# A change to a kernel

A Trainium2 kernel in Tile for eight cores. Each change is traced through the code before it is run; then its result is given, and at the end why.

## The inputs

From the reference program:

~~~python
D_MODEL = 1024
BATCH = 1
SEQ = 512
DEPTH = 2
HEAD_DIM = 64
MIX_WIDTH = D_MODEL
FOURIER_WIDTH = MIX_WIDTH // 2
N_HEADS = (MIX_WIDTH - FOURIER_WIDTH) // HEAD_DIM
N_KV_HEADS = 2
KV_GROUP = N_HEADS // N_KV_HEADS
WINDOW = 128
BLOCK = 128
ROPE_THETA = 10000.0
D_FF = 2816
CONV_WIDTH = 3
EPS = 1e-6
Q_COLS = N_HEADS * HEAD_DIM
KV_COLS = N_KV_HEADS * HEAD_DIM
IN_COLS = FOURIER_WIDTH + Q_COLS + 2 * KV_COLS
kernel_name = "hybrid_fourier_swa_convffn_encoder"
_drawn_inputs = setup_float32
def setup_float32(seed: int = 0) -> dict:
    key = jax.random.key(0)
    ks = jax.random.split(key, 16)
    f32 = jnp.float32
    res_scale = (2.0 * DEPTH) ** -0.5
    def nrm(k, shape, scale):
        return jax.random.normal(k, shape, f32) * scale
    return {
        "x": nrm(ks[0], (BATCH, SEQ, D_MODEL), 1.0),
        "norm1": 1.0 + nrm(ks[1], (DEPTH, D_MODEL), 0.02),
        "w_in": nrm(ks[2], (DEPTH, D_MODEL, IN_COLS), D_MODEL ** -0.5),
        "w_fourier": nrm(ks[3], (DEPTH, FOURIER_WIDTH, FOURIER_WIDTH), FOURIER_WIDTH ** -0.5),
        "b_fourier": nrm(ks[4], (DEPTH, FOURIER_WIDTH), 0.02),
        "q_norm": 1.0 + nrm(ks[5], (DEPTH, HEAD_DIM), 0.02),
        "k_norm": 1.0 + nrm(ks[6], (DEPTH, HEAD_DIM), 0.02),
        "sink": nrm(ks[7], (DEPTH, N_HEADS), 0.5),
        "g_fourier_out": 1.0 + nrm(ks[8], (DEPTH, FOURIER_WIDTH), 0.02),
        "g_attn_out": 1.0 + nrm(ks[9], (DEPTH, Q_COLS), 0.02),
        "w_o": nrm(ks[10], (DEPTH, MIX_WIDTH, D_MODEL), MIX_WIDTH ** -0.5 * res_scale),
        "norm2": 1.0 + nrm(ks[11], (DEPTH, D_MODEL), 0.02),
        "w_up": nrm(ks[12], (DEPTH, D_MODEL, 2 * D_FF), D_MODEL ** -0.5),
        "conv_w": nrm(ks[13], (DEPTH, CONV_WIDTH, 2 * D_FF), CONV_WIDTH ** -0.5),
        "conv_b": nrm(ks[14], (DEPTH, 2 * D_FF), 0.02),
        "w_down": nrm(ks[15], (DEPTH, D_FF, D_MODEL), D_FF ** -0.5 * res_scale),
    }
def setup_float32(seed=0):
    import zlib
    import numpy as np
    out = dict(_drawn_inputs(seed))
    spreads = {}
    factors = {'norm1': 3.169,
     'b_fourier': 3.3,
     'q_norm': 6.724,
     'k_norm': 7.362,
     'sink': 8.0,
     'g_fourier_out': 6.714,
     'g_attn_out': 5.834,
     'norm2': 5.515,
     'conv_b': 5.217}
    for name, (base, spread) in spreads.items():
        noise = np.random.default_rng([zlib.crc32(name.encode()), seed]).standard_normal(out[name].shape)
        drawn = base * np.exp(spread * noise) if base else spread * noise
        out[name] = __import__('jax').numpy.asarray(drawn.astype(out[name].dtype))
    for name, factor in factors.items():
        out[name] = (out[name] * factor).astype(out[name].dtype)
    return out
def setup_inputs():
    return {k: jnp.asarray(v).astype(jnp.bfloat16) for k, v in setup_float32(0).items()}
~~~

## The kernel

This version passes the check below. Lines that stand in the diff are not repeated here, as marked.

~~~python
import numpy as np
import ml_dtypes
import concourse.bass as bass
from concourse import mybir
# ... lines 5 to 10 stand in the diff
GROUPS = [list(range(8))]
NEG = -60000.0
def input_shard_spec():
    return {"w_down": (None, ALL, None)}
def _tok(r, f):
    return 32 * r + f if f < 32 else 256 + 32 * r + (f - 32)
def _consts():
    bf = ml_dtypes.bfloat16
    n = 512
    own = np.array([[_tok(r, f) for f in range(64)] for r in range(8)])
    gtok = np.array([[[_tok(r, 4 * p + g) for g in range(4)] for p in range(16)] for r in range(8)]).reshape(128, 4)
    idx = np.arange(n)
    ang = 2.0 * np.pi * ((idx[:, None] * idx[None, :]) % n) / n
    C = np.cos(ang) / np.sqrt(n)
    S = np.sin(ang) / np.sqrt(n)
    dft = np.stack([C, -S], 0).reshape(2, 4, 128, n).transpose(2, 0, 1, 3)
    seq = np.zeros((8, 128, 4, 2, 64), np.float32)
    for r in range(8):
        seq[r, :, :, 0, :] = C[gtok][:, :, own[r]]
        seq[r, :, :, 1, :] = S[gtok][:, :, own[r]]
    d = 64
    inv = 1.0 / (10000.0 ** (np.arange(0, d, 2, dtype=np.float32) / d))
    a = own[:, None, :].astype(np.float32) * inv[None, :, None]
    cos = np.cos(a)
    sin = np.sin(a)
    cos64 = np.concatenate([cos, cos], 1)
    sin64 = np.concatenate([-sin, sin], 1)
    rope = np.stack([np.concatenate([cos64, cos64], 1), np.concatenate([sin64, sin64], 1)], 2)
    natural = own.reshape(-1)
    maskT = np.where(np.abs(own[:, :, None] - natural[None, None, :]) <= 128, 0.0, NEG)
    perm = np.zeros((128, 128))
    for i in range(128):
        j = i + 32 if (i % 64) < 32 else i - 32
        perm[j, i] = 1.0
    blk = np.zeros((128, 128))
# ... lines 46 to 65 stand in the diff
    K = {k: nc.inline_tensor(v, name="cst_" + k) for k, v in _consts().items()}
    out = outs[0]
    pid = nc.sync.partition_id()
    from contextlib import ExitStack
    with ExitStack() as st:
        cp = st.enter_context(tc.sbuf_pool(name="const", bufs=1))
        wp = st.enter_context(tc.sbuf_pool(name="wts", bufs=1))
        ap = st.enter_context(tc.sbuf_pool(name="act", bufs=1))
        tp = st.enter_context(tc.sbuf_pool(name="tmp", bufs=1))
        tq = st.enter_context(tc.sbuf_pool(name="tmp2", bufs=2))
        ps = st.enter_context(tc.psum_pool(name="ps", bufs=2))
# ... lines 77 to 125 stand in the diff
                    in_=ins["w_o"][l, 512 + 256 * hh:768 + 256 * hh, :].rearrange("(i d) c -> d i c", d=64))
        def load_ffn(l):
            wu_ = ins["w_up"][l].rearrange("(k p) f -> p k f", p=128)
            for gv in range(2):
                dma(out=W[l]["up"][:, :, gv, :], in_=wu_[:, :, bass.ds(pid * 352 + 2816 * gv, 352)])
# ... lines 131 to 225 stand in the diff
            s = next(semi)
            inc = cc.remote_dma_broadcast_einops(dst, src, remote_sem=s, **kw)
# ... lines 228 to 283 stand in the diff
                    nc.tensor.matmul(psz[:, c, :], uvg[l][:, g, 128 * c:128 * c + 128], seq[:, g, :],
                                     start=(g == 0), stop=(g == 3))
            zt = tp.tile([128, 4, 128], BF, name="zt")
            nc.scalar.copy(zt[:], psz[:])
            psf = psum([128, 4, 64], F32, "b")
            for m in range(4):
                for c in range(4):
                    for cs in range(2):
                        nc.tensor.matmul(psf[:, m, :], dft[:, cs, c, 128 * m:128 * m + 128],
                                         zt[:, c, 64 * cs:64 * cs + 64], start=(c == 0 and cs == 0),
                                         stop=(c == 3 and cs == 1))
            fb = tp.tile([128, 4, 64], BF, name="fb")
# ... lines 296 to 305 stand in the diff
                for c in range(4):
                    nc.tensor.matmul(pso[:, m, :], w["of"][:, c, 128 * m:128 * m + 128], yfn[:, c, :],
                                     start=(c == 0), stop=(c == 3))
            xf = ap.tile([128, 8, 64], F32, name="xf")
            nc.vector.tensor_tensor(xf[:], xT[:], pso[:], ALU.add)
            mx = tp.tile([128, 4], F32, name="mx")
            mb = tp.tile([128, 4], BF, name="mb")
            D = tp.tile([128, 4, 128], BF, name="D")
            for hh in range(2):
# ... lines 315 to 321 stand in the diff
            nc.vector.tensor_tensor(D[:], eye.unsqueeze(1).to_broadcast([128, 4, 128]),
# ... lines 323 to 354 stand in the diff
                for c in range(4):
                    nc.tensor.matmul(pso[:, m, :], w["oa"][:, c, 128 * m:128 * m + 128], yan[:, c, :],
                                     start=(c == 0), stop=(c == 3))
# ... lines 358 to 365 stand in the diff
            for j in range(3):
                sz = 128 if j < 2 else 96
                cv = []
                for gv in range(2):
                    pu = psum([128, 512])
# ... lines 371 to 383 stand in the diff
                nc.scalar.activation(sg[0:sz, :], cv[0][0:sz, :], ACTF.Silu)
# ... lines 385 to 390 stand in the diff
                    sz = 128 if j < 2 else 96
                    nc.tensor.matmul(pd[:], w["dn"][0:sz, j, 128 * m:128 * m + 128], acts[j][0:sz, :],
                                     start=(j == 0), stop=(j == 2))
                dst = dp[l][:].rearrange("p s m (h f) -> p m h s f", h=2)[:, m]
                src = pd[:].rearrange("p (h s f) -> p h s f", h=2, s=8)
                if m % 2:
                    nc.vector.tensor_copy(dst, src)
                else:
                    nc.scalar.copy(dst, src)
            bcast(dg[l][:], dp[l][:].rearrange("p s m f -> p s (m f)"), rearrange="R p S c -> S p R c")
            px = psum([128, 512])
            for r in range(8):
                nc.tensor.matmul(px[:], eye, dg[l][:, r, :], start=(r == 0), stop=(r == 7))
            xT = ap.tile([128, 8, 64], F32, name=f"xT{l + 1}")
            nc.vector.tensor_tensor(xT[:], x2[:], px[:].rearrange("p (a b) -> p a b", a=8), ALU.add)
        xb = ap.tile([128, 8, 64], BF, name="xb")
        nc.vector.tensor_copy(xb[:], xT[:])
        po = psum([64, 1024], BF)
        for k in range(8):
            nc.tensor.transpose(po[:, 128 * k:128 * k + 128], xb[:, k, :], eye)
        ob = ap.tile([64, 1024], BF, name="ob")
        nc.vector.tensor_copy(ob[:], po[:])
        bcast(og, ob[:], repeat="R p (a c) -> S (a p) R c", sizes={"a": 2})
        for h in range(2):
            for a in range(2):
                nc.sync.dma_start(out=out[0, 256 * h:256 * h + 256, 512 * a:512 * a + 512].rearrange("(r f) c -> f r c", f=32),
                                  in_=og[64 * a + 32 * h:64 * a + 32 * h + 32, :, :])
~~~

## The check

Each version is built for the chip and then run in the instruction-level simulator with its race detector on. The run must end, and the outputs must be finite and agree with the reference within bounds. A version can fail by a data race, a semaphore race, a deadlock, NaN or inf, wrong values, a read of memory that it has not written, or a refusal by the build. The simulator fills memory that was never written with NaN and refuses most reads of bytes that still belong to an earlier tile. Tile gives a tile its slot at its first write; tiles of one tag take their slots in the order in which the code first writes them, while other ready work may be reordered; a deadlock over slots is found when the kernel is built.

## Change 1, to the kernel above

~~~diff
--- before.py
+++ after.py
@@ -5,6 +5,7 @@
 BF = mybir.dt.bfloat16
 HF = mybir.dt.float16
 F32 = mybir.dt.float32
+I32 = mybir.dt.int32
 ACTF = mybir.ActivationFunctionType
 ALU = mybir.AluOpType
 ALL = ("core_a", "core_b", "hbm")
@@ -46,20 +47,34 @@
     blk[:64, :64] = 1.0 / 64
     blk[64:, 64:] = 1.0 / 64
     eye = np.eye(128)
-    E0 = np.zeros((128, 128))
-    E0[:, 64:] = 1.0
-    E1 = np.zeros((128, 128))
-    E1[:, :64] = 1.0
-    mats = np.stack([eye, perm, blk, np.full((128, 128), 1.0), np.full((128, 128), 1.0 / 1024),
-                     np.full((128, 128), 1.0 / 512), E0, E1], 1)
-    irep = 60000.0 * np.tile(np.eye(64), (1, 4))
+    dup = np.zeros((128, 128))
+    swp = np.zeros((128, 128))
+    epsm = np.zeros((128, 128), np.float32)
+    hi = np.float32(ml_dtypes.bfloat16(1e-6))
+    epsm[0, :] = hi
+    epsm[1, :] = 1e-6 - hi
+    for i in range(128):
+        dup[i % 64, i] = 1.0
+        swp[(i % 64 + 32) % 64, i] = 1.0
+    mats = np.stack([eye, np.full((128, 128), 1.0 / 1024), epsm, perm, blk, np.full((128, 128), 1.0),
+                     np.full((128, 128), 1.0 / 512), dup, swp], 1)
+    sel = np.zeros((128, 5, 128), np.float32)
+    bck = np.zeros((128, 5, 128), np.float32)
+    for j in range(5):
+        for hh in range(2):
+            sel[64 * hh:64 * hh + 64, j, 2 * j + hh] = 1.0 / 64
+            bck[2 * j + hh, j, 64 * hh:64 * hh + 64] = 1.0
+    irep = np.zeros((128, 2, 256), np.float32)
+    irep[64:, 0] = 60000.0 * np.tile(np.eye(64), (1, 4))
+    irep[:64, 1] = irep[64:, 0]
     return {
         "dft": dft.reshape(128, -1).astype(bf),
         "seq": seq.reshape(8 * 128, 512).astype(bf),
         "rope": rope.reshape(8 * 128, 128).astype(np.float32),
         "maskT": maskT.reshape(8 * 64, 512).astype(np.float16),
         "mats": mats.reshape(128, -1).astype(bf),
-        "irep": irep.astype(np.float16),
+        "irep": irep.reshape(128, -1).astype(np.float16),
+        "selb": np.concatenate([sel, bck], 1).reshape(128, -1).astype(np.float16),
     }
 def kernel(tc, ins, outs):
     nc = tc.nc
@@ -77,49 +92,41 @@
         def ct(shape, dt, name):
             return cp.tile(shape, dt, name=name)
         dma = nc.sync.dma_start
+        mats = ct([128, 9, 128], BF, "mats")
+        md = K["mats"][:, :].rearrange("p (a b) -> p a b", b=128)
+        nc.scalar.dma_start(out=mats[:, 0:3, :], in_=md[:, 0:3, :])
+        eye, one1k, epsm, perm, blk64, one1, one512, dupm, swpm = [mats[:, i, :] for i in range(9)]
+        prow1 = ct([16, 128], BF, "prow1")
+        nc.scalar.dma_start(out=prow1[:], in_=ins["norm1"][:, :].rearrange("l (k p) -> (l k) p", p=128))
         xr = ct([64, 1024], BF, "xr")
         x2d = ins["x"][0]
         for h in range(2):
             dma(out=xr[32 * h:32 * h + 32, :], in_=x2d[bass.ds(pid * 32 + 256 * h, 32), :])
-        mats = ct([128, 8, 128], BF, "mats")
-        dma(out=mats[:].rearrange("p a b -> p (a b)"), in_=K["mats"][:, :])
-        eye, perm, blk64, one1, one1k, one512, E0, E1 = [mats[:, i, :] for i in range(8)]
         prow = ct([128, 128], BF, "prow")
-        nc.vector.memset(prow[:], 0.0)
-        dma(out=prow[0:16, :], in_=ins["norm1"][:, :].rearrange("l (k p) -> (l k) p", p=128))
-        dma(out=prow[16:32, :], in_=ins["norm2"][:, :].rearrange("l (k p) -> (l k) p", p=128))
-        dma(out=prow[32:40, :], in_=ins["g_fourier_out"][:, :].rearrange("l (k p) -> (l k) p", p=128))
-        for l in range(2):
-            for hh in range(2):
-                dma(out=prow[40 + 4 * l:44 + 4 * l, 64 * hh:64 * hh + 64],
-                    in_=ins["g_attn_out"][l, 256 * hh:256 * hh + 256].rearrange("(i d) -> i d", d=64))
-        for l in range(2):
-            for qi, nm in enumerate(("q_norm", "k_norm")):
-                r0 = 48 + l * 4 + qi * 2
-                src = ins[nm][l:l + 1, :]
-                for hh in range(2):
-                    dma(out=prow[r0:r0 + 1, 64 * hh:64 * hh + 64], in_=src)
-                    dma(out=prow[r0 + 1:r0 + 2, 64 * hh:64 * hh + 32], in_=src[:, 32:64])
-                    dma(out=prow[r0 + 1:r0 + 2, 64 * hh + 32:64 * hh + 64], in_=src[:, 0:32])
+        nc.gpsimd.memset(prow[:], 0.0)
         W = [{}, {}]
         for l in range(2):
             W[l]["up"] = wp.tile([128, 8, 2, 352], BF, name=f"wup{l}")
             W[l]["dn"] = wp.tile([128, 3, 1024], BF, name=f"wdn{l}")
-        def load_in(l):
+        def load_kvq(l):
             W[l]["kv"] = wp.tile([128, 8, 256], BF, name="wkv")
-            W[l]["u"] = wp.tile([128, 8, 512], BF, name="wu")
             W[l]["q"] = wp.tile([128, 8, 512], BF, name="wq")
             wi = ins["w_in"][l].rearrange("(k p) c -> p k c", p=128)
             dma(out=W[l]["kv"][:], in_=wi[:, :, 1024:1280])
-            dma(out=W[l]["u"][:], in_=wi[:, :, 0:512])
             dma(out=W[l]["q"][:], in_=wi[:, :, 512:1024])
-        def load_mid(l):
+        def load_u(l):
+            W[l]["u"] = wp.tile([128, 8, 512], BF, name="wu")
+            dma(out=W[l]["u"][:], in_=ins["w_in"][l].rearrange("(k p) c -> p k c", p=128)[:, :, 0:512])
+        bfp = [ct([128, 512], BF, f"bfp{l}") for l in range(2)]
+        for l in range(2):
+            nc.gpsimd.memset(bfp[l][:], 0.0)
+        def load_f(l):
             W[l]["f"] = wp.tile([128, 4, 512], BF, name="wf")
+            dma(out=W[l]["f"][:], in_=ins["w_fourier"][l].rearrange("(k p) c -> p k c", p=128))
+            dma(out=bfp[l][0:1, :], in_=ins["b_fourier"][l:l + 1, :])
+        def load_o(l):
             W[l]["of"] = wp.tile([128, 4, 1024], BF, name="wof")
             W[l]["oa"] = wp.tile([128, 4, 1024], BF, name="woa")
-            W[l]["bf"] = wp.tile([1, 512], BF, name="bfr")
-            dma(out=W[l]["f"][:], in_=ins["w_fourier"][l].rearrange("(k p) c -> p k c", p=128))
-            dma(out=W[l]["bf"][:], in_=ins["b_fourier"][l:l + 1, :])
             dma(out=W[l]["of"][:], in_=ins["w_o"][l, 0:512, :].rearrange("(k p) c -> p k c", p=128))
             for hh in range(2):
                 dma(out=W[l]["oa"][64 * hh:64 * hh + 64],
@@ -131,95 +138,133 @@
             wd_ = ins["w_down"][l]
             dma(out=W[l]["dn"][:, 0:2, :], in_=wd_[0:256, :].rearrange("(j p) c -> p j c", p=128))
             dma(out=W[l]["dn"][0:96, 2, :], in_=wd_[256:352, :])
-        load_in(0)
+        load_kvq(0)
+        dma(out=mats[:, 3:9, :], in_=md[:, 3:9, :])
+        selb = ct([128, 10, 128], HF, "selb")
+        dma(out=selb[:].rearrange("p a b -> p (a b)"), in_=K["selb"][:, :])
+        dma(out=prow[48:50, 0:64], in_=ins["q_norm"][:, :])
+        dma(out=prow[50:52, 0:64], in_=ins["k_norm"][:, :])
         rope = ct([128, 2, 64], F32, "rope")
         dma(out=rope[:].rearrange("p a b -> p (a b)"), in_=K["rope"][bass.ds(pid * 128, 128), :])
+        load_u(0)
+        kkt = ct([128, 2, 2, 512], HF, "kkt")
+        kk = [[kkt[:, l, hh, :] for hh in range(2)] for l in range(2)]
+        qq = ct([128, 2, 4, 64], HF, "qq")
         seq = ct([128, 4, 128], BF, "seq")
         dma(out=seq[:].rearrange("p a b -> p (a b)"), in_=K["seq"][bass.ds(pid * 128, 128), :])
-        kk, qq = [], []
-        for l in range(2):
-            kk.append([ct([128, 512], HF, f"kk{l}{hh}") for hh in range(2)])
-        qq = [ct([128, 4, 64], HF, f"qq{hh}") for hh in range(2)]
+        dma(out=qq[:].rearrange("p h a b -> p (h a b)"), in_=K["irep"][:, :])
         for hh in range(2):
             o = slice(64 - 64 * hh, 128 - 64 * hh)
-            dma(out=qq[hh][o].rearrange("p a b -> p (a b)"), in_=K["irep"][:, :])
             for l in range(2):
-                dma(out=kk[l][hh][o], in_=K["maskT"][bass.ds(pid * 64, 64), :])
+                dma(out=kkt[o, l, hh, :], in_=K["maskT"][bass.ds(pid * 64, 64), :])
         dft = ct([128, 2, 4, 512], BF, "dft")
         dma(out=dft[:].rearrange("p a b c -> p (a b c)"), in_=K["dft"][:, :])
+        load_f(0)
+        dma(out=prow[32:40, :], in_=ins["g_fourier_out"][:, :].rearrange("l (k p) -> (l k) p", p=128))
         sinkb = ct([128, 16], BF, "sinkb")
+        sk = ins["sink"].tensor if hasattr(ins["sink"], "tensor") else ins["sink"]
         for i2 in range(2):
-            dma(out=sinkb[64 * i2:64 * i2 + 64, 0:8],
-                in_=ins["sink"][:, :].rearrange("l (hp i) -> i (l hp)", i=2)[i2:i2 + 1, :].to_broadcast([64, 8])
-                if False else bass.AP(tensor=ins["sink"].tensor if hasattr(ins["sink"], "tensor") else ins["sink"],
-                                      offset=i2, ap=[[0, 64], [2, 8]]))
-        load_mid(0)
-        crow = ct([128, 128], BF, "crow")
-        nc.vector.memset(crow[:], 0.0)
+            dma(out=sinkb[64 * i2:64 * i2 + 64, 0:8], in_=bass.AP(tensor=sk, offset=i2, ap=[[0, 64], [2, 8]]))
+        load_o(0)
         for l in range(2):
-            for gv in range(2):
-                for j in range(3):
-                    sz = 128 if j < 2 else 96
-                    r0 = ((l * 2 + gv) * 3 + j) * 4
-                    c0 = pid * 352 + (2816 * gv + 128 * j)
-                    dma(out=crow[r0:r0 + 3, 0:sz], in_=ins["conv_w"][l][:, bass.ds(c0, sz)])
-                    dma(out=crow[r0 + 3:r0 + 4, 0:sz], in_=ins["conv_b"][l:l + 1, bass.ds(c0, sz)])
+            for hh in range(2):
+                dma(out=prow[40 + 4 * l:44 + 4 * l, 64 * hh:64 * hh + 64],
+                    in_=ins["g_attn_out"][l, 256 * hh:256 * hh + 256].rearrange("(i d) -> i d", d=64))
+        dma(out=prow[16:32, :], in_=ins["norm2"][:, :].rearrange("l (k p) -> (l k) p", p=128))
+        crow = ct([8, 2, 352], BF, "crow")
+        dma(out=crow[0:6], in_=ins["conv_w"][:, :, :].rearrange("l t (g c) -> (l t) g c", g=2)[:, :, bass.ds(pid * 352, 352)])
+        dma(out=crow[6:8], in_=ins["conv_b"][:, :].rearrange("l (g c) -> l g c", g=2)[:, :, bass.ds(pid * 352, 352)])
         load_ffn(0)
         load_ffn(1)
-        epst = ct([128, 1], F32, "epst")
-        nc.vector.memset(epst[:], 1e-6)
-        ones1 = ct([1, 64], BF, "ones1")
-        nc.vector.memset(ones1[:], 1.0)
+        ones64 = ct([128, 64], BF, "ones64")
+        nc.vector.memset(ones64[:], 1.0)
+        dum = ct([128, 4], F32, "dum")
+        selb_eye = ct([128, 128], HF, "eyh")
+        nc.gpsimd.tensor_copy(selb_eye[:], eye)
         def psum(shape, dt=F32, tag="a"):
             return ps.tile(shape, dt, name="p" + tag, tag=tag)
         xT = ap.tile([128, 8, 64], F32, name="xT0")
+        pn_ = psum([128, 16], BF, "s")
+        nc.tensor.transpose(pn_[:], prow1[:], eye[0:16, 0:16])
+        par1 = ct([128, 16], F32, "par1")
+        nc.vector.tensor_copy(par1[:], pn_[:])
         pt = psum([128, 8, 64], BF)
         for k in range(8):
             nc.tensor.transpose(pt[:, k, :], xr[:, 128 * k:128 * k + 128], eye[0:64, 0:64])
         nc.vector.tensor_copy(xT[:], pt[:])
+        sinkf = ct([128, 8], F32, "sinkf")
         par = ct([128, 128], F32, "par")
-        pp_ = psum([128, 128], BF)
-        nc.tensor.transpose(pp_[:], prow[:], eye)
-        nc.vector.tensor_copy(par[:], pp_[:])
-        cpar = ct([128, 128], F32, "cpar")
-        pc_ = psum([128, 128], BF)
-        nc.tensor.transpose(pc_[:], crow[:], eye)
-        nc.vector.tensor_copy(cpar[:], pc_[:])
-        sinkf = ct([128, 8], F32, "sinkf")
-        nc.vector.tensor_copy(sinkf[:], sinkb[:, 0:8])
+        cpar = ct([128, 6, 8], F32, "cpar")
         ctab = ct([128, 2, 2, 2, 64], F32, "ctab")
-        for l in range(2):
-            for qi in range(2):
-                c0 = 48 + l * 4 + qi * 2
-                for cs in range(2):
-                    nc.vector.tensor_scalar(ctab[:, l, qi, cs, :], rope[:, cs, :], par[:, c0 + cs:c0 + cs + 1],
-                                            0.125 if qi == 0 else 1.0, ALU.mult, ALU.mult)
-        def rstd(pss, w, name):
-            lnv = tp.tile([128, w], F32, name="ln_" + name)
-            nc.scalar.activation(lnv[:], pss, ACTF.Ln, bias=epst[:, 0:1])
-            rs = tp.tile([128, w], F32, name="rs_" + name)
-            nc.scalar.activation(rs[:], lnv[:], ACTF.Exp, scale=-0.5)
-            return rs
-        def norm(src, nk, ones, g, hname):
+        def params_qk():
+            parq = ct([128, 128], BF, "parq")
+            pp_ = psum([128, 128], BF, "r")
+            nc.tensor.transpose(pp_[0:64, 0:32], prow[32:64, 0:64], eye[32:64, 32:64])
+            nc.scalar.copy(parq[0:64, 0:32], pp_[0:64, 0:32])
+            pq_ = psum([128, 2, 4], F32, "s")
+            for a_ in range(2):
+                nc.tensor.matmul(pq_[:, a_, :], (dupm, swpm)[a_][0:64, :], parq[0:64, 16:20], start=True, stop=True)
+            gq = ct([128, 2, 4], F32, "gq")
+            nc.scalar.copy(gq[:], pq_[:])
+            for l in range(2):
+                for qi in range(2):
+                    for cs in range(2):
+                        nc.gpsimd.tensor_scalar(ctab[:, l, qi, cs, :], rope[:, cs, :],
+                                                gq[:, cs, 2 * qi + l:2 * qi + l + 1],
+                                                0.125 if qi == 0 else 1.0, ALU.mult, ALU.mult)
+        def params_rest():
+            nc.gpsimd.tensor_copy(sinkf[:], sinkb[:, 0:8])
+            pp_ = psum([128, 128], BF, "r")
+            nc.tensor.transpose(pp_[:], prow[:], eye)
+            nc.scalar.copy(par[:], pp_[:])
+        def params_conv():
+            pc_ = psum([128, 6, 8], BF, "r")
+            for gv in range(2):
+                for j in range(3):
+                    sz = 128 if j < 2 else 96
+                    nc.tensor.transpose(pc_[0:sz, 3 * gv + j, :], crow[:, gv, 128 * j:128 * j + sz], eye[0:8, 0:8])
+            cv_, pv_ = [t_[:].rearrange("p (g j) c -> p g j c", g=2) for t_ in (cpar, pc_)]
+            nc.scalar.copy(cv_[:, :, 0:2], pv_[:, :, 0:2])
+            nc.scalar.copy(cv_[0:96, :, 2], pv_[0:96, :, 2])
+        def newton(pss, out_dt, name):
+            v = tp.tile([128, 64], F32, name="nv_" + name)
+            y = tp.tile([128, 64], F32, name="ny_" + name)
+            z = tp.tile([128, 64], out_dt, name="nz_" + name)
+            t = tp.tile([128, 64], F32, name="nt_" + name)
+            V = nc.vector
+            V.tensor_scalar(y[:].bitcast(I32), pss.bitcast(I32), -0.5, 1597463007.0, ALU.mult, ALU.add)
+            for it in range(2):
+                V.tensor_tensor(t[:], y[:], y[:], ALU.mult)
+                V.scalar_tensor_tensor(t[:], t[:], -0.5, pss, ALU.mult, ALU.mult)
+                V.scalar_tensor_tensor((z if it else y)[:], t[:], 1.5, y[:], ALU.add, ALU.mult)
+            return z
+        def norm(src, nk, ones, g, hname, sil=False):
             sq = tp.tile([128, nk, 64], BF, name="sq" + str(nk))
-            nc.scalar.activation(sq[:], src, ACTF.Square)
             pss = psum([128, 64], F32, "s")
+            nc.tensor.matmul(pss[:], epsm, ones64[:], start=True, stop=False)
+            hk = nk // 2
+            for e in range(2):
+                nc.scalar.activation(sq[:, hk * e:hk * e + hk], src[:, hk * e:hk * e + hk], ACTF.Square)
             for k in range(nk):
-                nc.tensor.matmul(pss[:], ones, sq[:, k, :], start=(k == 0), stop=(k == nk - 1))
+                nc.tensor.matmul(pss[:], ones, sq[:, k, :], start=False, stop=(k == nk - 1))
+            if sil:
+                nc.scalar.activation(dum[:, 0:1], sq[:, nk - 1, 0:1], ACTF.Silu)
             xg = tp.tile([128, nk, 64], F32, name="xg" + str(nk))
             nc.vector.tensor_tensor(xg[:], src, g.unsqueeze(2).to_broadcast([128, nk, 64]), ALU.mult)
-            rs = rstd(pss[:], 64, "n")
+            rs = newton(pss[:], F32, "n")
             h = ap.tile([128, nk, 64], HF, name=hname)
-            nc.vector.tensor_tensor(h[:], xg[:], rs[:].unsqueeze(1).to_broadcast([128, nk, 64]), ALU.mult)
+            for e in range(2):
+                sl = slice(hk * e, hk * e + hk)
+                nc.vector.tensor_tensor(h[:, sl], xg[:, sl], rs[:].unsqueeze(1).to_broadcast([128, hk, 64]), ALU.mult)
             return h
-        uvs = [ap.tile([64, 704], BF, name=f"uvs{l}") for l in range(2)]
-        uvg = [ap.tile([128, 4, 704], BF, name=f"uvg{l}") for l in range(2)]
+        uvs = [ap.tile([64, 642], BF, name=f"uvs{l}") for l in range(2)]
+        uvg = [ap.tile([128, 4, 642], BF, name=f"uvg{l}") for l in range(2)]
         ks = [ap.tile([128, 64], HF, name=f"ks{l}") for l in range(2)]
         hg = [ap.tile([128, 8, 8, 64], HF, name=f"hg{l}") for l in range(2)]
         dp = [ap.tile([128, 8, 8, 64], BF, name="dp")] * 2
         dg = [ap.tile([128, 8, 512], BF, name=f"dg{l}") for l in range(2)]
         og = dg[0][:]
-        shared = [t[:] for l in range(2) for t in (uvg[l], kk[l][0], kk[l][1], hg[l], dg[l])]
+        shared = [t for l in range(2) for t in (uvg[l][:], kk[l][0], kk[l][1], hg[l][:], dg[l][:])]
         cc = st.enter_context(tc.collective(replica_groups=GROUPS, shared_outs=shared, sems=11))
         semi = iter(cc.sems)
         def bcast(dst, src, **kw):
@@ -228,56 +273,66 @@
             cc.wait_inc(s, inc, acquire=[dst])
         for l in range(2):
             w = W[l]
-            nc.vector.memset(uvs[l][:, 576:640], 1.0)
-            h = norm(xT[:], 8, one1k, par[:, 8 * l:8 * l + 8], "h1")
-            def qk_chain(psx, n, qi, dst):
-                kb = tp.tile([128, n, 64], HF, name=f"kb{n}")
-                nc.vector.tensor_copy(kb[:], psx[:])
-                sq = tp.tile([128, n, 64], BF, name=f"ksq{n}")
-                nc.scalar.activation(sq[:], psx[:], ACTF.Square)
-                prot = psum([128, n, 64], F32, "r")
-                nc.tensor.matmul(prot[:].rearrange("p a b -> p (a b)"), perm, kb[:].rearrange("p a b -> p (a b)"),
-                                 start=True, stop=True)
-                pss = psum([128, n, 64], F32, "s")
-                nc.tensor.matmul(pss[:].rearrange("p a b -> p (a b)"), blk64, sq[:].rearrange("p a b -> p (a b)"),
-                                 start=True, stop=True)
-                rs = rstd(pss[:].rearrange("p a b -> p (a b)"), n * 64, f"qk{n}")
-                t1 = tp.tile([128, n, 64], F32, name=f"t1_{n}")
-                t2 = tp.tile([128, n, 64], F32, name=f"t2_{n}")
-                cb = [ctab[:, l, qi, cs, :].unsqueeze(1).to_broadcast([128, n, 64]) for cs in range(2)]
-                nc.vector.tensor_tensor(t1[:], psx[:], cb[0], ALU.mult)
-                nc.vector.tensor_tensor(t2[:], prot[:], cb[1], ALU.mult)
-                nc.vector.tensor_tensor(t1[:], t1[:], t2[:], ALU.add)
-                for dap, h0, h1 in dst:
-                    nc.vector.tensor_tensor(dap, t1[h0:h1].rearrange("p a b -> p (a b)"), rs[h0:h1], ALU.mult)
-            psk = psum([128, 1, 64])
+            uv65 = uvs[l][:, 512:642].rearrange("t (h c) -> t h c", h=2)
+            nc.gpsimd.memset(uv65[:, :, 64:65], 1.0)
+            h = norm(xT[:], 8, one1k, par1[:, 8 * l:8 * l + 8], "h1")
+            if l == 0:
+                params_qk()
+            psqk = psum([128, 5, 64])
             for k in range(8):
-                nc.tensor.matmul(psk[:, 0, :], w["kv"][:, k, 0:128], h[:, k, :], start=(k == 0), stop=(k == 7))
+                nc.tensor.matmul(psqk[:, 4, :], w["kv"][:, k, 0:128], h[:, k, :], start=(k == 0), stop=(k == 7))
+            for i in range(4):
+                for hh in range(2):
+                    c0 = 256 * hh + 64 * i
+                    for k in range(8):
+                        nc.tensor.matmul(psqk[64 * hh:64 * hh + 64, i, :], w["q"][:, k, c0:c0 + 64],
+                                         h[:, k, :], start=(k == 0), stop=(k == 7))
+            kb = tp.tile([128, 5, 64], HF, name="kb")
+            nc.scalar.copy(kb[:], psqk[:])
+            sq5 = tp.tile([128, 5, 64], HF, name="sq5")
+            nc.scalar.activation(sq5[:], psqk[:], ACTF.Square)
+            psv = psum([64, 2, 64], F32, "b")
+            for k in range(8):
+                nc.tensor.matmul(psv[:].rearrange("t a b -> t (a b)"), h[:, k, :], w["kv"][:, k, 128:256],
+                                 start=(k == 0), stop=(k == 7))
             psu = psum([64, 512], F32, "b")
             for k in range(8):
                 nc.tensor.matmul(psu[:], h[:, k, :], w["u"][:, k, :], start=(k == 0), stop=(k == 7))
-            psv = psum([64, 128], F32, "b")
-            for k in range(8):
-                nc.tensor.matmul(psv[:], h[:, k, :], w["kv"][:, k, 128:256], start=(k == 0), stop=(k == 7))
-            nc.vector.tensor_copy(uvs[l][:, 0:512], psu[:])
-            nc.vector.tensor_copy(uvs[l][:, 512:576], psv[:, 0:64])
-            nc.vector.tensor_copy(uvs[l][:, 640:704], psv[:, 64:128])
-            bcast(uvg[l][:], uvs[l][:], repeat="R (p g) c -> S (R p) g c", sizes={"g": 4})
-            qk_chain(psk, 1, 1, [(ks[l][:], 0, 128)])
-            for hh in range(2):
-                hs = slice(64 * hh, 64 * hh + 64)
-                bcast(kk[l][hh][hs, :].rearrange("p (r f) -> p r f", r=8), ks[l][hs, :], repeat="R p f -> S p R f")
-            psq = psum([128, 4, 64])
-            for i in range(4):
-                for hh in range(2):
-                    for k in range(8):
-                        nc.tensor.matmul(psq[64 * hh:64 * hh + 64, i, :],
-                                         w["q"][:, k, 64 * (i + 4 * hh):64 * (i + 4 * hh) + 64], h[:, k, :],
-                                         start=(k == 0), stop=(k == 7))
-            qk_chain(psq, 4, 0, [(qq[hh][64 * hh:64 * hh + 64].rearrange("p a b -> p (a b)"), 64 * hh, 64 * hh + 64)
-                                 for hh in range(2)])
+            pss = psum([128, 64], F32, "s")
+            nc.tensor.matmul(pss[:], epsm, ones64[:], start=True, stop=False)
+            for i in range(5):
+                nc.tensor.matmul(pss[:], selb[:, i, :], sq5[:, i, :], start=False, stop=(i == 4))
+            prot = psum([128, 5, 64], F32, "r")
+            nc.tensor.matmul(prot[:].rearrange("p a b -> p (a b)"), perm, kb[:].rearrange("p a b -> p (a b)"),
+                             start=True, stop=True)
+            rqk = newton(pss[:], HF, "qk")
+            pbk = psum([128, 5, 64], F32, "s")
+            for i in (4, 0, 1, 2, 3):
+                nc.tensor.matmul(pbk[:, i, :], selb[:, 5 + i, :], rqk[:], start=True, stop=True)
+            t1 = tp.tile([128, 5, 64], F32, name="t1")
+            t2 = tp.tile([128, 5, 64], F32, name="t2")
+            for qi, sl, n in ((1, slice(4, 5), 1), (0, slice(0, 4), 4)):
+                cb = [ctab[:, l, qi, cs, :].unsqueeze(1).to_broadcast([128, n, 64]) for cs in range(2)]
+                nc.vector.tensor_tensor(t1[:, sl], kb[:, sl], cb[0], ALU.mult)
+                nc.vector.tensor_tensor(t2[:, sl], prot[:, sl], cb[1], ALU.mult)
+                nc.vector.tensor_tensor(t1[:, sl], t1[:, sl], t2[:, sl], ALU.add)
+                if qi == 1:
+                    nc.vector.tensor_tensor(ks[l][:], t1[:, 4, :], pbk[:, 4, :], ALU.mult)
+                    for hh in range(2):
+                        hs = slice(64 * hh, 64 * hh + 64)
+                        bcast(kk[l][hh][hs, :].rearrange("p (r f) -> p r f", r=8), ks[l][hs, :],
+                              repeat="R p f -> S p R f")
+                    nc.scalar.copy(uv65[:, :, 0:64], psv[:])
+                    nc.scalar.copy(uvs[l][:, 0:256], psu[:, 0:256])
+                    nc.vector.tensor_copy(uvs[l][:, 256:512], psu[:, 256:512])
+                    bcast(uvg[l][:], uvs[l][:], repeat="R (p g) c -> S (R p) g c", sizes={"g": 4})
+                else:
+                    for hh in range(2):
+                        hs = slice(64 * hh, 64 * hh + 64)
+                        nc.vector.tensor_tensor(qq[hs, hh], t1[hs, sl], pbk[hs, sl], ALU.mult)
             if l == 0:
-                load_in(1)
+                load_kvq(1)
+                load_u(1)
             psz = psum([128, 4, 128], F32, "b")
             for c in range(4):
                 for g in range(4):
@@ -296,10 +351,12 @@
             nc.scalar.copy(fb[:], psf[:])
             psy = psum([128, 4, 64], F32, "b")
             for m in range(4):
-                nc.tensor.matmul(psy[:, m, :], w["bf"][0:1, 128 * m:128 * m + 128], ones1[:], start=True, stop=False)
+                nc.tensor.matmul(psy[:, m, :], bfp[l][:, 128 * m:128 * m + 128], ones64[:], start=True, stop=False)
                 for c in range(4):
                     nc.tensor.matmul(psy[:, m, :], w["f"][:, c, 128 * m:128 * m + 128], fb[:, c, :],
                                      start=False, stop=(c == 3))
+            if l == 0:
+                params_rest()
             yfn = norm(psy[:], 4, one512, par[:, 32 + 4 * l:36 + 4 * l], "yfn")
             pso = psum([128, 8, 64], F32, "b")
             for m in range(8):
@@ -315,7 +372,7 @@
                 for p in range(2):
                     ix = 2 * hh + p
                     pS = psum([128, 512])
-                    nc.tensor.matmul(pS[:], qq[hh][:, 2 * p:2 * p + 2, :], kk[l][hh][:], start=True, stop=True)
+                    nc.tensor.matmul(pS[:], qq[:, hh, 2 * p:2 * p + 2, :], kk[l][hh], start=True, stop=True)
                     nc.vector.tensor_reduce(mx[:, ix:ix + 1], pS[:], mybir.AxisListType.X, ALU.max)
             nc.vector.tensor_tensor(mx[:], mx[:], sinkf[:, 4 * l:4 * l + 4], ALU.max)
             nc.vector.tensor_scalar(mb[:], mx[:], -1.0, None, ALU.mult)
@@ -323,32 +380,32 @@
                                     mb[:].unsqueeze(2).to_broadcast([128, 4, 128]), ALU.mult)
             es = tp.tile([128, 4], F32, name="es")
             nc.vector.tensor_tensor(es[:], sinkf[:, 4 * l:4 * l + 4], mb[:], ALU.add)
-            esb = tp.tile([128, 4], BF, name="esb")
-            nc.scalar.activation(esb[:], es[:], ACTF.Exp)
-            D2 = tp.tile([128, 4, 128], BF, name="D2")
-            nc.vector.tensor_tensor(D2[:], eye.unsqueeze(1).to_broadcast([128, 4, 128]),
-                                    esb[:].unsqueeze(2).to_broadcast([128, 4, 128]), ALU.mult)
+            nc.scalar.activation(es[:], es[:], ACTF.Exp)
             PT = [tp.tile([128, 512], BF, name=f"PT{g}") for g in range(4)]
             for g in range(4):
                 pT = psum([128, 512], F32, "a")
-                nc.tensor.matmul(pT[:], one1, D[:].rearrange("p a b -> p (a b)"), start=True, stop=False)
                 for hh in range(2):
                     nc.tensor.matmul(pT[:, 256 * hh:256 * hh + 256],
-                                     kk[l][hh][:].rearrange("p (q g) -> p g q", g=4)[:, g],
-                                     qq[hh][:].rearrange("p a b -> p (a b)"), start=False, stop=(hh == 1))
+                                     kk[l][hh].rearrange("p (q g) -> p g q", g=4)[:, g],
+                                     qq[:, hh].rearrange("p a b -> p (a b)"), start=(hh == 0), stop=False)
+                nc.tensor.matmul(pT[:], one1, D[:].rearrange("p a b -> p (a b)"), start=False, stop=True)
                 nc.scalar.activation(PT[g][:], pT[:], ACTF.Exp)
-            ya = tp.tile([128, 4, 64], F32, name="ya")
+            pY = psum([128, 2, 2, 65], F32, "b")
             for hh in range(2):
-                pY = psum([128, 256], F32, "b")
-                for g in range(4):
-                    nc.tensor.matmul(pY[:], uvg[l][:, g, 512 + 64 * hh:640 + 64 * hh],
-                                     PT[g][:, 256 * hh:256 * hh + 256], start=(g == 0), stop=False)
-                nc.tensor.matmul(pY[:], E1 if hh else E0, D2[:, 2 * hh:2 * hh + 2, :], start=False, stop=True)
-                yl, yh = 64 * hh, 64 * hh + 64
-                dl = 64 - yl
-                rec = tq.tile([128, 256], F32, name="rec")
-                nc.vector.reciprocal(rec[yl:yh, :], pY[dl:dl + 64, :])
-                nc.vector.tensor_tensor(ya[yl:yh].rearrange("p a b -> p (a b)"), pY[yl:yh, :], rec[yl:yh, :], ALU.mult)
+                for p in range(2):
+                    for g in range(4):
+                        nc.tensor.matmul(pY[:, p, hh, :], PT[g][:, 256 * hh + 128 * p:256 * hh + 128 * p + 128],
+                                         uvg[l][:, g, 512 + 65 * hh:577 + 65 * hh], start=(g == 0), stop=(g == 3))
+            den = tp.tile([128, 2, 2], F32, name="den")
+            nc.vector.tensor_tensor(den[:], pY[:, :, :, 64], es[:].rearrange("q (hh p) -> q p hh", p=2), ALU.add)
+            nc.vector.reciprocal(den[:], den[:])
+            yq = tp.tile([128, 2, 2, 64], HF, name="yq")
+            nc.vector.tensor_tensor(yq[:], pY[:, :, :, 0:64], den[:].unsqueeze(3).to_broadcast([128, 2, 2, 64]), ALU.mult)
+            ya = psum([128, 4, 64], HF, "r")
+            eyh = selb_eye[:]
+            for p in range(2):
+                nc.tensor.transpose(ya[:, 2 * p:2 * p + 2, :].rearrange("p a b -> p (a b)"),
+                                    yq[:, p].rearrange("q h d -> q (h d)"), eyh)
             yan = norm(ya[:], 4, one512, par[:, 40 + 4 * l:44 + 4 * l], "yan")
             pso = psum([128, 8, 64], F32, "b")
             for m in range(8):
@@ -358,8 +415,10 @@
             x2 = ap.tile([128, 8, 64], F32, name="x2")
             nc.vector.tensor_tensor(x2[:], xf[:], pso[:], ALU.add)
             if l == 0:
-                load_mid(1)
-            h2 = norm(x2[:], 8, one1k, par[:, 16 + 8 * l:24 + 8 * l], "h2")
+                load_f(1)
+                load_o(1)
+                params_conv()
+            h2 = norm(x2[:], 8, one1k, par[:, 16 + 8 * l:24 + 8 * l], "h2", sil=True)
             bcast(hg[l][:], h2[:], repeat="R p k f -> S p R k f")
             hv = hg[l][:].rearrange("p r k (h f) -> p k h r f", h=2)
             acts = []
@@ -371,13 +430,14 @@
                     for k in range(8):
                         nc.tensor.matmul(pu[0:sz, :], w["up"][:, k, gv, 128 * j:128 * j + sz], hv[:, k],
                                          start=(k == 0), stop=(k == 7))
-                    c0 = ((l * 2 + gv) * 3 + j) * 4
+                    cp_ = cpar[0:sz, 3 * gv + j, :]
+                    ctap = [cp_[:, 3 * l + t:3 * l + t + 1] for t in range(3)]
                     t = tq.tile([128, 512], F32, name="cv%d" % gv)
-                    nc.scalar.activation(t[0:sz, :], pu[0:sz, :], ACTF.Identity, bias=cpar[0:sz, c0 + 3:c0 + 4],
-                                         scale=cpar[0:sz, c0 + 1:c0 + 2])
-                    nc.vector.scalar_tensor_tensor(t[0:sz, 1:512], pu[0:sz, 0:511], cpar[0:sz, c0:c0 + 1],
+                    nc.scalar.activation(t[0:sz, :], pu[0:sz, :], ACTF.Identity, bias=cp_[:, 6 + l:7 + l],
+                                         scale=ctap[1])
+                    nc.vector.scalar_tensor_tensor(t[0:sz, 1:512], pu[0:sz, 0:511], ctap[0],
                                                    t[0:sz, 1:512], ALU.mult, ALU.add)
-                    nc.vector.scalar_tensor_tensor(t[0:sz, 0:511], pu[0:sz, 1:512], cpar[0:sz, c0 + 2:c0 + 3],
+                    nc.vector.scalar_tensor_tensor(t[0:sz, 0:511], pu[0:sz, 1:512], ctap[2],
                                                    t[0:sz, 0:511], ALU.mult, ALU.add)
                     cv.append(t)
                 sg = tq.tile([128, 512], F32, name="sg")
@@ -385,6 +445,7 @@
                 at = tp.tile([128, 512], BF, name=f"at{j}")
                 nc.gpsimd.tensor_tensor(at[0:sz, :], sg[0:sz, :], cv[1][0:sz, :], ALU.mult)
                 acts.append(at)
+            nc.scalar.activation(dum[0:96, 1:2], sg[0:96, 0:1], ACTF.Exp)
             for m in range(8):
                 pd = psum([128, 512], F32, "b")
                 for j in range(3):
~~~

### Trace

1. Hunks in order.
 - Constants: `mats` grows to 9 (adds `epsm`, `dup`, `swp`), `irep` becomes [128,2,256], `selb` is new.
 - Loads: `mats` in two DMAs, `prow1`, `crow` [8,2,352], `bfp`, split load functions; `kkt` and `qq` become single tiles.
 - Parameters: `params_qk`, `params_rest` and `params_conv` use PSUM tags "r" and "s" and GpSimd.
 - `newton` replaces Ln/Exp; `norm` starts `pss` with an eps matmul.
 - `uvs` and `uvg` narrow to 642 columns.
 - q and k share `psqk`; the kk broadcasts precede uvg.
 - Attention: pT order, `pY` with a ones column, transposed `ya`.
 - Convolution taps move to `cpar[.., 3*gv+j, ..]`; two `dum` activations are added.

2. Constants. `epsm` rows 0 and 1 hold hi and 1e-6−hi; against `ones64` every element of pss receives 1e-6. `dup[i%64,i]` and `swp[(i%64+32)%64,i]` give g[i%64] and its half-swap, as the removed DMAs did. `irep[64:,0]` and `irep[:64,1]` match the old `o = 64-64*hh`; the source is [128,512] and `qq` flattens to 512. Layer q values overwrite only `qq[hs, hh]`, so the identity halves survive.

3. Who writes `prow`? GpSimd zeroes it, then DMAs fill 16:32, 32:40, 40:48, 48:52. All are issued in code before `params_qk`. Transposing `prow[32:64, 0:64]` puts rows 48..51 in columns 16..19, and only `parq[0:64,16:20]` is read, inside the written 0:32. Column 2*qi+l is q0,q1,k0,k1, matching the DMA rows. Input and identity both start at partition 32. `par` no longer carries norm1, but h1 reads `par1`, filled from `prow1` before the first norm.

4. `crow` rows are 3l+t for taps and 6+l for bias. The transposes give [sz,8] at index 3*gv+j. The copies take j 0..1 on 128 rows and j=2 on 0:96 only, and the convolution reads `cpar[0:sz,...]`. No unwritten row is read, and 8 two-byte elements form an even run.

5. GpSimd legality: its new operations use prow, bfp, uvs, sinkb/sinkf, rope/gq/ctab and eye/eyh, all SBUF. Copies out of `pp_`, `pq_` and `pc_` are on ScalarE. `gq` is evacuated before ctab uses it.

6. `newton`: is an int32 computation in fp32 legal and accurate? The Trainium skill's VectorE page says integer operands are converted and exact only below 2^24; here the rounding at about 1.07e9 costs at most some tens in the bit pattern, negligible in the mantissa. The result stays below 2^31. The seed error of about 3.4% falls to 0.17%, then to 5e-6. Each instruction has one PSUM tensor input (`pss`). The tile `v` is never written or read by any instruction.

7. qk statistics. `sel` sends the mean of squares of slot j, half hh, to row 2j+hh. Rows 10..127 hold only 1e-6, giving about 1000, finite in fp16, and `bck` multiplies them by zero. q has a spread near 3, so squares in fp16 stay far below 65504. `pbk[:,i,:]` restores the row to its 64 partitions. Head order c0 = 256hh+64i equals the old 64(i+4hh).

8. PSUM groups. psqk slot 4 finishes before slot 0 starts; each q group (8 k) ends before the next start in its quadrants. For pss the eps matmul starts and the rest accumulate. For pT, hh=0 has `start=(hh == 0)`, hh=1 has start False on columns 256:512. Does hh=1 add stale data? The skill's PSUM page says `first_mm` clears the bits of the whole 2 KiB bank over the written quadrants; M=128 covers all four. hh=1 overwrites, and D then adds on all 512 columns. Could hh=1 be issued first? pT tiles follow pS in tag "a" with two slots; pS 2 and 3 (hh=1) must be drained before pT 0 and 1 write. Both kk halves and both qq halves are ready then, so code order has no reason to break.

9. psu is read by ScalarE (0:256) and VectorE (256:512) from the same bank. Is that a collision? The raw chip would raise it, reads included, but Tile serializes any same-bank pair of two engines within a tensor. The same holds for ya and psy under Square and the xg multiply.

10. Slots, 2 each. "s" in layer 0: pn_, pss(h1), pq_, pss(qk), pbk, then the norms. pss(h1) is released by newton of h1 and pq_ by the gq copy; neither depends on a later tile. "r": pp_, prot, pp_, ya, pc_; prot is released by the q pass before ya. "b": psv, psu, then psz, which waits on the uv copies that precede it; psf, psy, pso, pY, pso and the pd tiles drain in order. "a": pt, psqk, pS, pT, pu, px and the final po, all short-lived. No cycle. Every tile fits a bank: psqk, prot and pbk are 1280 bytes, pY 1040.

11. Broadcasts. Per layer kk×2, uvg, hg, dg: 5, twice, plus og is 11, equal to `sems=11`. The order is the same on all cores, and each has its own semaphore. Sending ks needs ctab from GpSimd, issued earlier; nothing before it needs uvg. Remote kk writes land on `hs` of kkt while local mask DMAs land on `o`: disjoint partitions. Shared entries are now APs inside one tile; the receiving slices were already partial APs. How `tc.collective` registers an AP is not printed, so no fault can be drawn from it.

12. uvs coverage: 0:256 ACT, 256:512 DVE, 512:576 and 577:641 from psv, 576 and 641 memset. All 642 are written before the send.

13. Attention. PT row q of group g is token position 4q+g, and uvg row R*16+p is the same position. `pY[:, p, hh, :]` has partition (a%2)*64+f, matching es column 2hh+p through `"q (hh p) -> q p hh"`. Column 64 holds the denominator sum, plus the sink term. The transpose of `yq[:,p]` gives row 64hh+d, slots 2p and 2p+1, the old ya layout; input, identity and output are all fp16. `norm` reads ya from PSUM on ScalarE and VectorE, each with one PSUM input.

14. Bias: `bfp` rows 1..127 are zero, row 0 is the DMA, so K=128 adds b exactly once. `dum`: the Silu input is written sq; the Exp input is `sg[0:96]` of j=2, written for 96 rows, with values of some tens at most, so no overflow. Table warming does not alter data.

15. Weight reuse: load_kvq(1) and load_u(1) come after all layer-0 reads of wkv, wq and wu; load_f(1) and load_o(1) follow the second pso. Removed names epst, ones1, E0, E1 and D2 have no remaining printed reader. Additions (selb 2560 B, bfp, mats) roughly balance the removed D2, rec, ln/rs and narrower uvg.

16. Weighing: no fault found. The riskiest new access is the pT matmul of hh=1 without start, closed by the bank-wide clear of hh=0; next is psu read by two engines, closed by Tile's bank tracking. Residual risk lies in builder treatment of the kkt slices in `shared` and the unused `v`. The forecast is a pass.

Verdict before the run: it passes the check (chance of passing: 80 in 100).

### Result

The version passed the check.

## Why change 1 passed

A near version read memory that it had not written, or went out of bounds:

~~~text
concourse.bass_interp.WorkerFailure: Worker process crashed during simulation: 1 (exit code 1), 2 (exit code 1), 3 (exit code 1), 4 (exit code 1), 5 (exit code 1), 6 (exit code 1), 7 (exit code 1), 8 (exit code 1)
Worker 1 raised RuntimeError: Attempt to read data for psum tensor pr_692 (id: 30) accessed memory that's potentially conflicting with
- pr_370 (line 185, id: 10)
(The other workers' errors are in this exception's `raised`, and on stderr.)
~~~

From that version to this one:

~~~diff
--- before.py
+++ after.py
@@ -224,5 +224,7 @@
                     sz = 128 if j < 2 else 96
                     nc.tensor.transpose(pc_[0:sz, 3 * gv + j, :], crow[:, gv, 128 * j:128 * j + sz], eye[0:8, 0:8])
-            nc.scalar.copy(cpar[:], pc_[:])
+            cv_, pv_ = [t_[:].rearrange("p (g j) c -> p g j c", g=2) for t_ in (cpar, pc_)]
+            nc.scalar.copy(cv_[:, :, 0:2], pv_[:, :, 0:2])
+            nc.scalar.copy(cv_[0:96, :, 2], pv_[0:96, :, 2])
         def newton(pss, out_dt, name):
             v = tp.tile([128, 64], F32, name="nv_" + name)
~~~

The place most easily broken is the third convolution block, which has only 96 rows. `params_conv` transposes `crow[:, gv, 128 * j:128 * j + sz]` into `pc_[0:sz, 3 * gv + j, :]`, so for j=2 rows 96 to 127 of the PSUM tile `pc_` are never written. The printed version copies j 0 and 1 on all rows, then `nc.scalar.copy(cv_[0:96, :, 2], pv_[0:96, :, 2])`, so each byte read was written under that tile.

The near version differs only there: it had `nc.scalar.copy(cpar[:], pc_[:])`. Its message says a read of `pr_692` met bytes of `pr_370`. `psum` names tiles "p"+tag, so both belong to tag "r"; from the differing lines, `pr_692` is `pc_`, and `pr_370` is layer 0's `prot`: counted in code order they are the 30th and the 10th `psum` call, which fits the ids 30 and 10. `prot` is three tag-"r" tiles before `pc_`, and its bytes were still in the slot that `pc_` took. The rule, from the message and the stated check, is that most reads of bytes still belonging to an earlier tile are refused.

The later readers need nothing more: `cp_ = cpar[0:sz, 3 * gv + j, :]` takes 96 rows for j=2. On the chip, the old copy would only have placed stale values in `cpar` rows that no printed line reads (not run).

The trace in hindsight. Step 4 decided it: j=2 is copied on 0:96 only. Step 10's tag-"r" order for layer 0 is right, and the q pass is the last reader of `prot`, before `ya`. Strict two-slot rotation would give `pc_` the slot of the second `pp_`; the message names `prot` instead, so the slots did not rotate strictly. False in its wording: step 6, "Each instruction has one PSUM tensor input". Three of the seven instructions of `newton` read `pss` and the other four read no PSUM; what matters is that none has two. Step 8's "Could hh=1 be issued first?" ends on "code order has no reason to break", a guess rather than an ordering rule. Step 11 left registration of `shared` open and step 6 the unwritten `v`; the run settles that both build and simulate.

To carry over. When a partial-row transpose or matmul fills a PSUM tile from a rotating tag, check that its evacuation reads only the rows written for each block; later readers skipping those rows does not save the copy.
